# A change to a kernel

A Trainium2 kernel in raw Bass. Each change is traced through the code before it is run; then its result is given, and at the end why.

## The inputs

From the reference program:

~~~python
D_MODEL = 2048
BATCH = 1
SEQ = 512
DEPTH = 2
D_MIX = D_MODEL
SSD_WIDTH = D_MIX // 2
SSD_HEAD_DIM = 64
SSD_HEADS = SSD_WIDTH // SSD_HEAD_DIM
SSD_GROUPS = 2
SSD_STATE = 128
SSD_CONV = 4
SSD_CHUNK = 128
SSD_CONV_DIM = SSD_WIDTH + 2 * SSD_GROUPS * SSD_STATE
CFM_WIDTH = D_MIX // 4
CFM_KERNEL = 31
ATT_WIDTH = D_MIX // 4
ATT_HEAD_DIM = 64
ATT_V_DIM = 2 * ATT_HEAD_DIM
ATT_HEADS = ATT_WIDTH // ATT_V_DIM
Q_BLOCK = 128
ROPE_THETA = 10000.0
EPS = 1e-6
SPLIT_SIZES = (
    SSD_WIDTH,
    SSD_CONV_DIM,
    SSD_HEADS,
    CFM_WIDTH,
    CFM_WIDTH,
    CFM_WIDTH,
    ATT_HEADS * 2 * ATT_HEAD_DIM,
    ATT_HEADS * 2 * ATT_HEAD_DIM,
    ATT_HEADS * ATT_V_DIM,
    ATT_WIDTH,
)
D_IN = 6160
DEPTH_2 = 1
PLE_DIM = 256
ATT_HEADS_2 = 16
ATT_HD = 64
ATT_W = ATT_HEADS_2 * ATT_HD
ROT_DIM = ATT_HD // 4
ROPE_THETA_2 = 500000.0
DILATION_CFG = ((128, 1), (512, 4), (2048, 16))
HG_HEADS = 8
HG_DK = 128
HG_DV = 128
HG_W = HG_HEADS * HG_DV
HG_CHUNK = 64
def setup_inputs(seed=0):
    out = dict(first_inputs(seed))
    for name, value in second_inputs(seed + 1).items():
        if name != "x":
            out[name + "_2"] = value
    return out
def setup_inputs(seed=0):
    import zlib
    import numpy as np
    out = dict(_drawn_inputs(seed))
    spreads = {}
    factors = {'norm_w': 3.254,
     'ssd_conv_b': 3.446,
     'ssd_norm_w': 5.198,
     'cfm_conv_b': 8.0,
     'cfm_ln_w': 8.0,
     'cfm_ln_b': 8.0,
     'att_q_norm_w': 8.0,
     'att_k_norm_w': 8.0,
     'att_lambda_q1': 2.686,
     'att_lambda_k1': 4.326,
     'att_lambda_q2': 5.711,
     'att_lambda_k2': 8.0,
     'att_subln_w': 8.0,
     'lb_fwd_2': 64.0,
     'lb_bwd_2': 64.0,
     'ssd_d': 8.0,
     'g_pre_2': 5.572,
     'g_post_2': 8.0,
     'g_hg_2': 8.0,
     'g_ple_2': 7.817}
    for name, (base, spread) in spreads.items():
        noise = np.random.default_rng([zlib.crc32(name.encode()), seed]).standard_normal(out[name].shape)
        drawn = base * np.exp(spread * noise) if base else spread * noise
        out[name] = __import__('jax').numpy.asarray(drawn.astype(out[name].dtype))
    for name, factor in factors.items():
        out[name] = (out[name] * factor).astype(out[name].dtype)
    return out
~~~

## The kernel

This version passes the check below. Parts that the changes do not touch are left out, as marked.

~~~python
import math
from contextlib import ExitStack
import numpy as np
import concourse.bass as bass
from concourse import mybir
F32 = mybir.dt.float32
F32R = mybir.dt.float32r
I32 = mybir.dt.int32
ALU = mybir.AluOpType
ACT = mybir.ActivationFunctionType
AX = mybir.AxisListType
P = 128
T = 512
D = 2048
KT = D // P
NC = T // P
DEPTH = 2
EPS = 1e-6
SSD_W, SSD_H, SSD_HD = 1024, 16, 64
# ... lines 20 to 28 left out
def _columns(spec):
    at, out = 0, {}
    for name, n in spec:
        out[name] = at
        at += n
    return out, at
PAR1, NPAR1 = _columns([
# ... lines 36 to 42 stand in the diff
NLEV = 6 * 4 * 32
LEVELS = (16, 8, 4, 2, 1, 0)
TWO_PI = 2.0 * math.pi
LOG_FLOOR = -64.0 * math.log(2.0)
PI_PARTS = (6.28125, 0.00193023681640625, 5.066394805908203e-06)
PI_PARTS = PI_PARTS + (TWO_PI - sum(PI_PARTS),)
class Signal:
    def __init__(self, sem, when, step):
        self.sem, self.step, self.value, self.when = sem, step, 0, when
    def inc(self, *event):
        self.value += self.step
        if event:
            self.when[event] = self.value
        return self.sem, self.step
    def mark(self, *event):
        self.when[event] = self.value
    def at(self, *event):
        return self.sem, self.when.get(event, 1)
    def now(self):
        return self.sem, self.value
# ... lines 63 to 65 left out
class Signals:
    def __init__(self, ctx, nc, when):
        def signal(name, step=1):
            return Signal(ctx.enter_context(nc.semaphore(f"s_{name}")), when.setdefault(name, {}), step)
        self.unit, self.pe, self.act, self.dve = signal("unit"), signal("pe"), signal("act"), signal("dve")
        self.hi, self.lo = signal("hi"), signal("lo")
        self.piece = [[signal(f"piece{b}{n}", 16) for n in range(PIECES)] for b in range(2)]
# ... lines 73 to 81 stand in the diff
    if h == 3:
        return [("az", l, 1), ("az", l, 2), ("az", l, 3)]
    return [("k", l, h + 1), ("v", l, h + 1), ("q", l, h + 2) if h < 2 else ("az", l, 0)]
def band_after(i):
    return ([(n, 2, i + 1) for n in ("bq", "bk", "bv", "bg")] if i < 7
# ... lines 87 to 89 left out
def _numbered():
    names = []
    for l in range(DEPTH):
# ... lines 93 to 100 left out
            names += att_after(l, h)
        names += [("wo", l, j) for j in range(KT)]
    for i in range(8):
        names += [(n, 2, i) for n in ("bq", "bk", "bv", "bg")]
# ... lines 105 to 111 stand in the diff
FIRST = {l: [("bc", l, v) for v in range(4)] for l in range(DEPTH)}
FIRST[2] = [(n, 2, 0) for n in ("bq", "bk", "bv", "bg")]
UNSCALED = [name for names in FIRST.values() for name in names]
BY_DVE = frozenset(u for name, u in UNIT.items() if (name[0] == "wo" and name[1] < DEPTH) or name in UNSCALED)
def _banks():
    bank, last, held = {}, {}, {}
    for name, u in UNIT.items():
# ... lines 119 to 124 left out
        elif name in UNSCALED and FIRST[l].index(name) >= 2:
            b = {2: 4, 3: 2}[FIRST[l].index(name)]
        bank[u], last[u], held[b] = b, held.get(b), u
# ... lines 128 to 138 left out
PIECES = 4
PIECE = KT * P // PIECES
CS16 = [slice(k * P, (k + 1) * P) for k in range(KT)]
M31 = CFM_K - 1
CS = [slice(c * P, (c + 1) * P) for c in range(NC)]
# ... lines 144 to 146 left out
def par2(m, name, j=0, n=1):
    return m.par2[:, PAR2[name] + j:PAR2[name] + j + n]
def gain(m, stage):
    return par1(m, "norm_w", 0, KT) if stage < DEPTH else par2(m, "g_pre", 0, KT)
def cols(t, table, name, n):
    return t[:, table[name]:table[name] + n]
def chunks(ap):
    return ap.rearrange("p (c n) -> p c n", n=P)
def flat(ap):
    return ap.rearrange("p a n -> p (a n)")
# ... lines 157 to 160 left out
        self.nc, self.at = nc, (nc.sbuf_base + 31) // 32 * 32
        big = self.tile
        self.xT = big("xT", [P, KT, T])
        self.y = self.xT
        self.h_hi, self.h_lo = big("h_hi", [P, KT, T], F32R), big("h_lo", [P, KT, T], F32R)
        self.w_raw = [big(f"w_raw{b}", [P, KT * P]) for b in range(2)]
        self.w_hi = [big(f"w_hi{b}", [P, KT * P], F32R) for b in range(2)]
        self.w_lo = [big(f"w_lo{b}", [P, KT * P], F32R) for b in range(2)]
        self.con = big("con", [P, NCON])
        self.ident, self.ones, self.tri = (cols(self.con, CON, n, P) for n in ("ident", "ones", "tri"))
        self.pick = cols(self.con, CON, "pick", SSD_H)
        self.sumsq, self.newton = big("sumsq", [P, T]), big("newton", [P, T])
        self.raw_m = [big(f"raw{n}", [P, MARGIN + T]) for n in range(5)]
        self.raw = [r[:, MARGIN:] for r in self.raw_m]
        self.par1, self.par2 = big("par1", [P, NPAR1]), big("par2", [P, NPAR2])
        self.rs_ssd = big("rs_ssd", [P, T])
        self.lqk, self.lam = big("lqk", [P, 2]), big("lam", [P, 4])
        self.lb, self.one_lb, self.less_lb = (big(n, [P, 2, 8]) for n in ("lb", "one_lb", "less_lb"))
        self.bank = [ctx.enter_context(nc.psum_tensor(f"bank{b}", [P, T], F32)) for b in range(8)]
        self.base = self.at
        self.at = SBUF_END - 4 * NCON1
# ... lines 182 to 186 left out
        self.rec, self.last = Recurrent(self), Last(self)
# ... lines 188 to 195 left out
        self.at = self.base
# ... lines 197 to 199 left out
        self.sq = [m.bank[b] for b in (4, 5, 6, 7)]
# ... lines 201 to 204 left out
        self.rs, self.tmp, self.root = m.rs_ssd, m.raw[4], m.bank[6]
# ... lines 206 to 217 left out
        m.at = m.norm.end
# ... lines 219 to 222 left out
        self.parts = m.raw[3]
# ... lines 224 to 230 left out
        self.mu, self.rs, self.tmp = t("mu"), t("rs"), t("tmp")
# ... lines 232 to 240 left out
        m.at = m.cfm.uc_end
        self.wT = [t(f"wT{b}", [P, NC, P]) for b in range(2)]
        m.at = m.cfm.end
# ... lines 244 to 252 left out
        self.sq = [m.bank[2 + b] for b in range(2)]
# ... lines 254 to 260 left out
        m.at = m.norm.end
# ... lines 262 to 269 left out
class Recurrent:
    def __init__(self, m):
# ... lines 272 to 277 left out
        m.at = m.band.low_end
        self.gx = t("gx", [P, 2, T])
        assert m.at <= m.norm.end
        m.at = m.norm.end
# ... lines 282 to 287 left out
        self.diag = weights[:, :].rearrange("p (c n) -> p c n", n=T + P)
        assert m.at >= m.band.end
        self.cum, self.gz = t("cum", [P, 2, NC, P + 1]), t("gz")
class Last:
# ... lines 292 to 315 stand in the diff
    t, bank = nc.tensor, m.bank
    pe, act, dve = s.pe, s.act, s.dve
    def leave(*name):
        pe.mark("fence", *name)
    def begin(u):
        if LAST[u] is not None:
            t.wait_ge(*(dve if LAST[u] in BY_DVE else act).at("evac", LAST[u]))
    def tiles(u, lo, hi):
        b = u % 2
        for k in range(lo, hi):
            if k % (KT // PIECES) == 0:
                t.wait_ge(*s.lo.at(u, k // (KT // PIECES)))
# ... lines 328 to 333 left out
    def unit(name, part=0, parts=1):
        u, size = UNIT[name], KT // parts
        if part == 0:
            begin(u)
        tiles(u, part * size, part * size + size)
# ... lines 339 to 341 left out
    def behind(names, stage, lo, hi, free=None):
        us = [UNIT[name] for name in names]
        if lo == 0:
            for u in us:
                begin(u)
        for k in range(lo, hi):
            if stage is not None:
                t.wait_ge(*dve.at("h_lo", stage, k))
            for u in us:
                mm = tiles(u, k, k + 1)
            if k < KT - 1 and (free is not None or k % 4 == 3):
                mm.then_inc(*pe.inc("free", free, k))
            if k < KT - 1 and k % 4 == 3:
                pe.mark("piece", us[0], k // 4)
    def mean_square(*name):
        t.matmul(bank[2][:, :], m.ones, m.sumsq[:, :], start=True, stop=True).then_inc(*pe.inc("ms", *name))
    def first_pair():
        behind(FIRST[0][0:2], ("raw", 0), 0, KT)
    def norm(stage):
        behind(FIRST[stage][0:2], ("raw", stage), 0, 4)
        t.wait_ge(*dve.at("sumsq", stage - 1, KT - 1))
        mean_square("norm", stage)
        behind(FIRST[stage][0:2], ("raw", stage), 4, KT)
    def ssd(l):
        q = m.ssd
        t.wait_ge(*s.wd.at(l))
        for k in range(0, KT, 4):
            if l == 0 and k == 8:
                t.wait_ge(*s.con.at("con"))
                t.wait_ge(*dve.at("sumsq", "x", KT - 1))
# ... lines 372 to 377 left out
        t.wait_ge(*dve.at("ms", "norm", l))
        behind(FIRST[l][2:4], None, 0, 2, l)
        t.wait_ge(*act.at("dt_parts", l))
        t.matmul(bank[3][0:SSD_H, :], m.pick, q.parts[:, :], start=True, stop=True).then_inc(*pe.inc("dt", l))
        behind(FIRST[l][2:4], None, 2, 4, l)
        t.wait_ge(*dve.at("lqk", l))
        t.matmul(bank[5][:, 0:2], m.ones[0:64, :], m.lqk[0:64, :], start=True, stop=True).then_inc(*pe.inc("lam", l))
# ... lines 385 to 511 left out
    def attention(l):
# ... lines 513 to 524 left out
        def turn(h, qb):
            n = 4 * h + qb
            ps = (bank[3], bank[7])[qb % 2]
# ... lines 528 to 677 left out
    def recurrent():
# ... lines 679 to 722 left out
        def finish(j):
            t.wait_ge(*act.at("osq", 3, j))
            t.matmul(bank[7][:, :], m.ones, q.th[0][:, :], start=True, stop=True).then_inc(*pe.inc("ms", "rec", j))
        def freeing(name, part):
# ... lines 727 to 730 left out
            mm.then_inc(*pe.inc("read", 2, part))
# ... lines 732 to 756 left out
        gate, pair = ("hg", 2, 7), (("wo", 2, 0), ("wo", 2, 1))
        def keep_running(n):
            spare = bank[BANK[UNIT["hg", 2, 6]]]
            t.wait_ge(*act.at("evac", UNIT["hg", 2, 6]))
# ... lines 761 to 779 left out
        behind(pair, ("out", 2), 0, 4)
        combine(7)
        behind(pair, ("out", 2), 4, 6)
        finish(7)
        behind(pair, ("out", 2), 6, KT)
# ... lines 785 to 849 stand in the diff
            norm(l)
        ssd(l)
        conformer(l)
        attention(l)
# ... lines 854 to 858 left out
def scalar_engine(nc, io, m, s):
    a, bank = nc.scalar, m.bank
# ... lines 861 to 865 left out
    def evac(name, dst):
# ... lines 867 to 869 left out
        a.activation(dst, bank[BANK[u]][:, :], ACT.Copy).then_inc(*act.inc("evac", u))
    def rstd(dst, tmp, *name):
        a.wait_ge(*dve.at("ms", *name))
        a.wait_ge(*act.now())
        a.activation(dst, tmp, ACT.Abs_reciprocal_sqrt).then_inc(*act.inc("rs", *name))
    def silu_parts(src, half, th, *name):
        a.wait_ge(*act.now())
        a.activation(half, src, ACT.Copy, scale=0.5).then_inc(*act.inc())
        a.wait_ge(*act.now())
        a.activation(th, src, ACT.Tanh, scale=0.5).then_inc(*act.inc("silu", *name))
    def keep_x(stage, j):
        if j % 4 == 3:
            at = slice(j - 3, j + 1)
            a.dma_start(io["xs"][at, :, :].rearrange("a p n -> p a n"), m.xT[:, at, :]).then_inc(*s.xs.inc("x", stage))
    def fetch_x(stage):
        for n in range(4):
            at = slice(4 * n, 4 * n + 4)
            a.wait_ge(*dve.at("h_lo", ("out", stage), 4 * n + 3))
            kept = io["x"] if stage == 0 else io["xs"]
            a.dma_start(m.xT[:, at, :], kept[at, :, :].rearrange("a p n -> p a n")).then_inc(*s.xr[n].inc(stage))
    def round_y(stage, lo, hi):
        a.wait_ge(*act.now())
        a.activation(flat(m.h_hi[:, lo:hi, :]), flat(m.y[:, lo:hi, :]), ACT.Copy).then_inc(*act.inc("h_hi", stage, lo))
    def raw_hi(stage, j, src):
        a.wait_ge(*act.now())
        a.activation(m.h_hi[:, j, :], src, ACT.Copy, scale=gain(m, stage)[:, j:j + 1]).then_inc(*act.inc("h_hi", ("raw", stage), j))
    def first_pair():
        q = m.first
        a.dma_start(m.par1[:, :], io["par1"][0, :, :]).then_inc(*s.par.inc(0))
        a.wait_ge(*dve.at("zeroed"))
        a.activation(m.newton[:, 0:1], m.sumsq[:, 0:1], ACT.Square).then_inc(*act.inc())
        a.wait_ge(*s.par.at(0))
        def square(n):
            if n >= 4:
                a.wait_ge(*dve.at("sumsq", "x", n - 4))
            a.wait_ge(*act.now())
            a.activation(q.sq[n % 4][:, :], m.xT[:, n, :], ACT.Square).then_inc(*act.inc("squared", n))
        for n in range(KT):
# ... lines 908 to 910 left out
            if n == 2:
                a.dma_start(m.con[:, :], io["con"]).then_inc(*s.con.inc("con"))
            if n == 6:
                a.dma_start(m.ssd.wd[:, :, :], io["wdt"][0, :, :, :]).then_inc(*s.wd.inc(0))
# ... lines 915 to 918 left out
        a.dma_start(m.con1[:, :], io["con1"]).then_inc(*s.con1.inc("con1"))
# ... lines 920 to 942 left out
        a.activation(z, z, ACT.Exp, scale=-1.0).then_inc(*act.inc("dt_z", l))
# ... lines 944 to 1044 left out
    def conformer(l):
        q = m.cfm
        fence("cfm", l)
        def gate(c):
            a.wait_ge(*act.at("evac", UNIT["g", l, c]))
            if c:
                a.wait_ge(*dve.at("up", l, c - 1))
            a.wait_ge(*act.now())
            a.activation(q.th[:, :], m.raw[1], ACT.Tanh, scale=0.5).then_inc(*act.inc())
            a.wait_ge(*act.now())
            a.activation(q.tmp[:, :], m.raw[0], ACT.Copy, scale=0.5).then_inc(*act.inc("gate", l, c))
# ... lines 1056 to 1073 left out
        sq = (q.th, q.tmp)
# ... lines 1075 to 1087 left out
        for p in range(2):
# ... lines 1089 to 1094 left out
            a.activation(flat(q.th4[:, 2 * p:2 * p + 2, :]), flat(q.uc[:, 2 * p:2 * p + 2, :]), ACT.Tanh,
                         scale=0.5).then_inc(*act.inc("uth", l, p))
# ... lines 1097 to 1114 left out
        for at in (0, 64):
            for dst, src in ((at, at + 32), (at + 32, at)):
                a.dma_start(q.tq[n][dst:dst + 32, :], q.uq[n][src:src + 32, :]).then_inc(*s.half[n].inc("att", l, h))
    def attention(l):
# ... lines 1119 to 1124 left out
        def gate(h):
            if h >= 2:
                a.wait_ge(*dve.at("gated", l, h - 2))
            a.wait_ge(*act.now())
            a.activation(q.tq[h % 2][:, :], m.raw[(3, 0, 1, 2)[h]], ACT.Tanh, scale=0.5).then_inc(*act.inc("silu", "az", l, h))
        def scores(h, qb):
# ... lines 1131 to 1133 left out
            for c in range(2):
                a.wait_ge(*act.now())
                a.activation(q.sc[b][c][:, 0:w], q.sc[b][c][:, 0:w], ACT.Exp, scale=0.125, bias=sm[:, 2 + c:3 + c],
                             accum_out=sm[:, 4 + c:5 + c]).then_inc(*act.inc("exp", l, n))
# ... lines 1138 to 1251 left out
    def banded():
# ... lines 1253 to 1287 left out
        def scores(n):
            sm, sc = q.sm[n % 2], q.sc[n % 2]
            a.wait_ge(*dve.at("max", 2, n))
            for hh in range(2):
                a.wait_ge(*act.now())
                a.activation(sc[hh][:, :], sc[hh][:, :], ACT.Exp, scale=0.125, bias=sm[:, 2 + hh:3 + hh],
                             accum_out=sm[:, 4 + hh:5 + hh]).then_inc(*act.inc("exp", 2, n))
# ... lines 1295 to 1325 left out
    def recurrent():
# ... lines 1327 to 1382 left out
        def output(j):
            a.wait_ge(*pe.at("o", 3, j))
            a.wait_ge(*act.now())
            a.activation(m.y[:, 8 + j, :], bank[2][:, :], ACT.Copy).then_inc(*act.inc("oT", 3, j))
# ... lines 1387 to 1389 left out
            a.activation(q.th[0][:, :], m.y[:, 8 + j, :], ACT.Square).then_inc(*act.inc("osq", 3, j))
        def rstd_ln(j):
            a.wait_ge(*dve.at("ms", "rec", j))
            a.wait_ge(*act.now())
            a.activation(q.th[0][:, :], q.th[1][:, :], ACT.Ln).then_inc(*act.inc())
        def rstd_exp(j):
            a.wait_ge(*act.now())
            a.activation(q.th[0][:, :], q.th[0][:, :], ACT.Exp, scale=-0.5).then_inc(*act.inc("rs", "rec", j))
# ... lines 1398 to 1449 left out
        a.wait_ge(*dve.at("gated", 3, 6))
        round_y(stage, 12, KT - 1)
        rstd(q.th[0][:, :], q.th[1][:, :], "rec", 7)
        a.wait_ge(*dve.at("gated", 3, 7))
        round_y(stage, KT - 1, KT)
        fetch_x(2)
# ... lines 1456 to 1472 stand in the diff
            a.activation(m.h_hi[:, j, :], m.xT[:, j, :], ACT.Copy).then_inc(*act.inc("h_hi", "post", j))
        def turned_x(j):
# ... lines 1475 to 1493 stand in the diff
            if j >= 2:
                a.wait_ge(*dve.at("sumsq", 2, j - 2))
            a.wait_ge(*act.now())
            a.activation(q.sq[j % 2][:, :], bank[BANK[u]][:, :], ACT.Square).then_inc(*act.inc("zsq", j))
            a.wait_ge(*act.now())
            a.activation(q.z[:, j, :], bank[BANK[u]][:, :], ACT.Copy, scale=par2(m, "g_post", j)).then_inc(*act.inc("evac", u))
# ... lines 1500 to 1549 stand in the diff
        conformer(l)
        attention(l)
        out_product(l)
    banded()
    recurrent()
    last()
def vector_engine(nc, m, s):
    v, bank = nc.vector, m.bank
# ... lines 1558 to 1562 left out
    def rstd_sum(tmp, src, scale, *name):
        v.wait_ge(*dve.now())
        v.tensor_scalar(tmp, src, scale, EPS, ALU.mult, ALU.add).then_inc(*dve.inc("ms", *name))
    def rstd(dst, tmp, *name):
        v.wait_ge(*act.at("rs", *name))
        v.wait_ge(*dve.now())
        v.tensor_tensor(m.newton[:, :], dst, dst, ALU.mult).then_inc(*dve.inc())
        v.wait_ge(*dve.now())
        v.scalar_tensor_tensor(m.newton[:, :], m.newton[:, :], -0.5, tmp, ALU.mult, ALU.mult).then_inc(*dve.inc())
        v.wait_ge(*dve.now())
        v.scalar_tensor_tensor(dst, m.newton[:, :], 1.5, dst, ALU.add, ALU.mult).then_inc(*dve.inc("rstd", *name))
        v.wait_ge(*dve.now())
    def add_square(sq, *name):
        v.wait_ge(*dve.now())
        v.tensor_tensor(m.sumsq[:, :], m.sumsq[:, :], sq, ALU.add).then_inc(*dve.inc(*name))
    def zero_sumsq():
        v.wait_ge(*dve.now())
        v.memset(m.sumsq[:, :], 0.0).then_inc(*dve.inc())
# ... lines 1581 to 1584 left out
    def low(stage, j, src):
        v.wait_ge(*act.at("h_hi", stage, j))
        v.wait_ge(*dve.now())
        v.tensor_tensor(m.h_lo[:, j, :], src, m.h_hi[:, j, :].bitcast(F32), ALU.subtract).then_inc(
            *dve.inc("h_lo", stage, j))
    def low_flat(stage, lo, hi, y=m.y, rounded=None):
        v.wait_ge(*act.at("h_hi", stage, lo if rounded is None else rounded))
        v.wait_ge(*dve.now())
        v.tensor_tensor(flat(m.h_lo[:, lo:hi, :]), flat(y[:, lo:hi, :]), flat(m.h_hi[:, lo:hi, :]).bitcast(F32), ALU.subtract).then_inc(
# ... lines 1594 to 1596 left out
    def first_pair():
        q = m.first
        v.memset(m.sumsq[:, :], 0.0).then_inc(*dve.inc("zeroed"))
# ... lines 1600 to 1612 left out
    def raw_low(stage, j):
        v.wait_ge(*act.at("h_hi", ("raw", stage), j))
        v.wait_ge(*dve.now())
        v.scalar_tensor_tensor(m.h_lo[:, j, :], m.xT[:, j, :], gain(m, stage)[:, j:j + 1], m.h_hi[:, j, :].bitcast(F32), ALU.mult,
                               ALU.subtract).then_inc(*dve.inc("h_lo", ("raw", stage), j))
    def root(stage):
# ... lines 1619 to 1642 left out
            v.tensor_tensor(m.raw[n], bank[BANK[u]][:, :], m.norm.rs[:, :], ALU.mult).then_inc(*dve.inc("evac", u))
# ... lines 1644 to 1807 left out
        for n, at in enumerate(order):
# ... lines 1809 to 1823 left out
    def conformer(l):
# ... lines 1825 to 1860 left out
        sq = (q.th, q.tmp)
# ... lines 1862 to 1907 left out
    def attention(l):
# ... lines 1909 to 1941 left out
        def gate(h):
            y, b = m.y[:, 12 + h, :], h % 2
            v.wait_ge(*act.at("silu", "az", l, h))
            v.wait_ge(*dve.now())
            v.scalar_tensor_tensor(q.uq[b][:, :], q.tq[b][:, :], 1.0, m.raw[(3, 0, 1, 2)[h]], ALU.add, ALU.mult).then_inc(
                *dve.inc())
            v.wait_ge(*dve.now())
            v.scalar_tensor_tensor(y, y, 0.5, q.uq[b][:, :], ALU.mult, ALU.mult).then_inc(*dve.inc("gated", l, h))
# ... lines 1950 to 1997 left out
            v.tensor_tensor(m.xT[:, j, :], bank[BANK[u]][:, :], m.xT[:, j, :], ALU.add).then_inc(*dve.inc("evac", u))
# ... lines 1999 to 2033 left out
        inc, exc = slice(1, P + 1), slice(0, P)
# ... lines 2035 to 2081 left out
        for part in PI_PARTS:
# ... lines 2083 to 2139 left out
    def recurrent():
# ... lines 2141 to 2174 left out
        def blocks(j):
# ... lines 2176 to 2184 left out
            v.tensor_reduce(q.near[:, :], q.small[:, :, :].rearrange("p l x -> p x l"), AX.X, ALU.add).then_inc(*dve.inc("near", j))
        def mean(j):
            v.wait_ge(*pe.at("ms", "rec", j))
            rstd_sum(q.th[1][:, :], bank[7][:, :], 0.25 / P, "rec", j)
        def finish(j):
# ... lines 2190 to 2192 left out
            v.scalar_tensor_tensor(y, y, par2(m, "g_hg"), q.th[0][:, :], ALU.mult, ALU.mult).then_inc(*dve.inc("o", 3, j))
        def open_gate(j):
            rec_twice_silu(q.gz[:, :], m.raw[4], m.sumsq[:, :], "hg", j)
        def gate(j):
            y = m.y[:, 8 + j, :]
            v.wait_ge(*dve.now())
            v.scalar_tensor_tensor(y, y, 0.25, q.gz[:, :], ALU.mult, ALU.mult).then_inc(*dve.inc("gated", 3, j))
# ... lines 2200 to 2246 left out
        gate(7)
        low(stage, KT - 1, m.y[:, KT - 1, :])
    def last():
        q = m.last
        fence("last")
        zero_sumsq()
# ... lines 2253 to 2296 stand in the diff
        conformer(l)
        attention(l)
        out_product(l)
    banded()
    recurrent()
    last()
def pool_engine(nc, m, s):
    g = nc.gpsimd
    def split(u, n):
        b, part = u % 2, slice(n * PIECE, (n + 1) * PIECE)
        g.tensor_scalar(m.w_hi[b][:, part], m.w_raw[b][:, part], 1.0, 1.0, ALU.mult, ALU.mult).then_inc(*s.hi.inc(u, n))
        g.wait_ge(*s.hi.at(u, n))
        g.tensor_tensor(m.w_lo[b][:, part], m.w_raw[b][:, part], m.w_hi[b][:, part].bitcast(F32), ALU.subtract).then_inc(
# ... lines 2310 to 2315 left out
    while u < N_UNITS:
# ... lines 2317 to 2320 left out
        for n in range(PIECES):
            if behind_pair and n < PIECES - 1:
                g.wait_ge(*s.pe.at("piece", u - 2, n))
            elif u - 1 in OUT_PAIR and n < PIECES - 1:
                g.wait_ge(*s.pe.at("read", OUT_PAIR[u - 1], n))
            elif n == 0 or behind_pair or u - 1 in OUT_PAIR:
                g.wait_ge(*s.unit.at(us[-1] - 2))
# ... lines 2328 to 2333 stand in the diff
        nc.sync.dma_start(m.xT[:, lo:hi, :], io["x"][lo:hi, :, :].rearrange("a p n -> p a n")).then_inc(*s.x[b].inc("x"))
    def pieces(n):
        for u in range(2):
            at = slice(n * PIECE, (n + 1) * PIECE)
            nc.sync.dma_start(m.w_raw[u][:, at], io["wall"][u, :, at]).then_inc(*s.piece[u][n].inc("w"))
# ... lines 2339 to 2346 left out
    pieces(3)
    for u in range(2, N_UNITS):
        b = u % 2
        nc.sync.wait_ge(*s.lo.at(u - 2, PIECES - 1))
# ... lines 2351 to 2357 stand in the diff
    with ExitStack() as ctx:
        m, s = Memory(ctx, nc), Signals(ctx, nc, when)
        sync_engine(nc, io, m, s)
        pool_engine(nc, m, s)
        tensor_engine(nc, m, s)
        scalar_engine(nc, io, m, s)
        vector_engine(nc, m, s)
def _constants():
# ... lines 2366 to 2386 left out
    for h in LEVELS:
        m = (s == t) if h == 0 else ((s // (2 * h) == t // (2 * h)) & (s // h != t // h))
        lev.append(np.tile(m.astype(f), (1, 4)))
# ... lines 2390 to 2396 left out
def _units(w):
    k, n = w.shape
    return w.reshape(KT, P, n // P, P).transpose(2, 1, 0, 3).reshape(n // P, P, KT * P)
def _layout(a):
    f = np.float32
    parts = []
    for l in range(DEPTH):
# ... lines 2404 to 2414 left out
        for h in range(4):
            parts += [four[n][j:j + 1] for n, _, j in att_after(l, h)]
        parts.append(_units(a["w_out"][l]))
    w = a["w_in_2"][0]
    nine = [_units(w[:, 1024 * n:1024 * (n + 1)]) for n in range(9)]
    for j in range(8):
        parts += [s[j:j + 1] for s in nine[:4]]
    of = {"hq": nine[4], "hf": nine[5], "hb": nine[6], "hv": nine[7], "hg": nine[8]}
# ... lines 2423 to 2429 stand in the diff
        wdt[l, :, :, 0:SSD_H] = a["w_in"][l][:, COL_DT:COL_DT + SSD_H].reshape(KT, P, SSD_H).transpose(1, 0, 2)
    cols = lambda v: v.reshape(-1, P).T
    par1 = np.zeros((DEPTH, P, NPAR1), f)
    for l in range(DEPTH):
        def put(name, v):
            par1[l, :v.shape[0], PAR1[name]:PAR1[name] + v.shape[1]] = v
        put("norm_w", cols(a["norm_w"][l]))
# ... lines 2437 to 2444 left out
        put("qn", np.tile(a["att_q_norm_w"][l], 2)[:, None])
        put("kn", np.tile(a["att_k_norm_w"][l], 2)[:, None])
        put("subln", a["att_subln_w"][l][:, None])
        put("dt_bias", a["ssd_dt_bias"][l][:, None])
        put("a_log", a["ssd_a_log"][l][:, None])
        put("lq", np.stack([a["att_lambda_q1"][l], a["att_lambda_q2"][l]], 1))
        put("lk", np.stack([a["att_lambda_k1"][l], a["att_lambda_k2"][l]], 1))
# ... lines 2452 to 2462 stand in the diff
    a = {n: np.asarray(v) for n, v in inputs.items()}
    a["lbf"], a["lbb"] = a["lb_fwd_2"], a["lb_bwd_2"]
    arrays = {n: np.ascontiguousarray(v) for n, v in _layout(a).items()}
    def program(when):
        nc = bacc.Bacc("TRN2", target_bir_lowering=False, num_devices=1, dynamic_dma_scratch_size=1024)
        io = {n: nc.dram_tensor(f"in_{n}", v.shape, mybir.dt.from_np(v.dtype), kind="ExternalInput").ap()
              for n, v in arrays.items()}
        io["out"] = nc.dram_tensor("out", (T, D), F32, kind="ExternalOutput").ap()
        io["xs"] = nc.dram_tensor("x_scratch", (KT, P, T), F32).ap()
        io["acs"] = nc.dram_tensor("acs_scratch", (SSD_H, T), F32).ap()
# ... lines 2473 to 2479 left out
~~~

## The check

Each version is built for the chip and then run in the instruction-level simulator with its race detector on. The run must end, and the outputs must be finite and agree with the reference within bounds. A version can fail by a data race, a semaphore race, a deadlock, NaN or inf, wrong values, a read of memory that it has not written, or a refusal by the build. The simulator fills memory that was never written with NaN and refuses most reads of bytes that still belong to an earlier tile. The race detector takes semaphore waits and drains, with what follows from them, as order. Queue order serves between TensorE's matmuls and transposes, except in the row-tile case below; on another engine it does not order a compute instruction's write after an earlier compute instruction's read, whatever the distance. It also counts as data races, when nothing orders them, two engines on one PSUM bank and 32-partition quadrant, reads included; two matmuls from different row tiles of one tiling mode into one bank and quadrant; and two Pool instructions in which different Q7 cores both read or both write the same 16 partitions, the cores being counted from each operand's start partition. A wait on an engine's compute instruction covers its earlier compute instructions. Most reads of SBUF or PSUM bytes last written under another tensor's name are refused, padding included.

## Change 1, to the kernel above

~~~diff
--- before.py
+++ after.py
@@ -36,7 +36,7 @@
     ("norm_w", KT), ("conv_w", N_CONV * SSD_K), ("conv_b", N_CONV), ("d", 8), ("ssd_norm_w", 8),
     ("cfm_w", 4 * CFM_K), ("cfm_b", 4), ("ln_w", 4), ("ln_b", 4), ("qn", 1), ("kn", 1), ("subln", 1),
     ("dt_bias", 1), ("a_log", 1), ("lq", 2), ("lk", 2), ("lam_init", 1), ("one_minus", 1)])
-PAR2, NPAR2 = _columns([("g_pre", KT), ("g_post", KT), ("g_ple", KT), ("g_hg", 1), ("lbf", 16), ("lbb", 16)])
+PAR2, NPAR2 = _columns([("g_pre", KT), ("g_post", KT), ("g_hg", 1), ("lbf", 16), ("lbb", 16)])
 CON, NCON = _columns([("ident", P), ("ones", P), ("tri", P), ("pick", SSD_H)])
 CON1, NCON1 = _columns([("blk", P), ("cos", T), ("sin", T), ("causal", T)])
 CON2, NCON2 = _columns([("band", 896), ("inv", 1)])
@@ -73,9 +73,10 @@
         self.half = [signal(f"half{n}", 16) for n in "qk"]
         self.raw = [signal(f"raw{b}", 16) for b in range(2)]
         self.con, self.con1, self.par, self.wd, self.pos, self.p = (signal(n, 16) for n in ("con", "con1", "par", "wd", "pos", "p"))
+        self.gple, self.pool = signal("gple", 16), signal("pool")
         self.par2 = signal("par2", 16)
         self.acs, self.abc, self.xs = (signal(n, 16) for n in ("acs", "abc", "xs"))
-        self.wpp, self.out = ([signal(f"{n}{b}", 16) for b in range(2)] for n in ("wpp", "out"))
+        self.out = [signal(f"out{b}", 16) for b in range(2)]
         self.x = [signal(f"x{b}", 16) for b in range(len(X_PARTS))]
         self.xr = [signal(f"xr{b}", 16) for b in range(4)]
 def att_after(l, h):
@@ -105,7 +106,7 @@
     names += [(n, 2, 0) for n in ("hf", "hb", "hq", "hv")]
     for j in range(8):
         names += rec_after(j)
-    names += [("wo", 2, j) for j in range(KT)] + [("pg", 2, j) for j in range(KT)]
+    names += [("wo", 2, j) for j in range(KT)] + [("e", 2, n) for n in range(2)] + [("pg", 2, j) for j in range(KT)]
     return {name: u for u, name in enumerate(names)}
 UNIT = _numbered()
 N_UNITS = len(UNIT)
@@ -292,24 +293,26 @@
     def __init__(self, m):
         t = m.stage("last")
         self.z = t("z", [P, KT, T])
-        self.yo = t("yo", [P, 4, T])
+        self.phi, self.plo = (t(n, [P, 2, T], F32R) for n in ("phi", "plo"))
+        top = m.at
+        m.at -= 16 * T
+        self.gple = t("gple", [P, 4, T])
+        assert m.at == top
         self.early = t("early", [P, 8, T])
-        self.pin = self.early[:, 0:4, 0:2 * P]
-        self.rs, self.tmp = t("rs"), m.raw[4]
-        self.sums, self.root, self.step = (t(n, [P, 2 * NC]) for n in ("sums", "root", "step"))
+        self.rs, self.tmp, self.post = t("rs"), m.raw[4], m.bank[2]
+        self.sums, self.root, self.step = t("sums", [P, NC, NC]), t("root", [P, NC]), t("step", [P, 2 * NC])
+        self.part, self.power = t("part", [P, NC]), t("power", [P, 1])
         self.sq = [m.bank[4 + b] for b in range(2)]
-        self.pT = m.raw[0:2]
-        self.w = [self.yo[:, 2 * b:2 * b + 2, :] for b in range(2)]
-        self.gate = [self.yo[:, b, :] for b in range(2)]
-        self.gained = [self.yo[:, 2 + b, :] for b in range(2)]
-        self.e = [self.early[:, j, :] for j in range(8)] + [self.z[:, 3, :], m.raw[2], m.raw[3], self.z[:, 7, :]]
-        self.e += [m.rs_ssd[:, :], m.newton[:, :], m.raw[4], self.rs[:, :]]
-    def turned(self, j):
-        return self.z[:, j // 4:KT:4, j % 4 * P:j % 4 * P + P]
+        self.junk = m.bank[3]
+        self.p = m.raw[0:2]
+        self.e = [self.early[:, j, :] for j in range(8)] + m.raw[0:4] + [m.rs_ssd[:, :], self.rs[:, :], m.raw[4], m.newton[:, :]]
 EARLY_BANK = (3, 6, 7)
-FREED_BY = {8: 3, 11: 7, 13: 0, 14: 0, 15: KT - 1}
-def product_bank(j):
-    return EARLY_BANK[j % 3] if j < 8 else 2 + j % 2
+GATE_BANK = (0, 1, 4, 5)
+SCRATCH_E = 13
+def gate_done(s, n, c):
+    return s.unit.at(UNIT["pg", 2, 4 * n + 3]) if c == NC - 1 else s.pe.at("gate", n, c)
+def product_done(s, j):
+    return s.unit.at(UNIT["e", 2, j // 8]) if j % 8 == 7 else s.pe.at("e", j)
 def ssd_after(l, i):
     return [(n, l, j) for j in (i + 1, i + 5) for n in ("x", "z")] if i < 3 else [("a", l, 0), ("g", l, 0)]
 def tensor_engine(nc, m, s):
@@ -785,65 +788,59 @@
     def last():
         q = m.last
         leave("last")
-        for j in range(2, 8):
-            unit(("wo", 2, j))
-        t.wait_ge(*s.p.at("p"))
-        for k in range(2):
-            for c in range(NC):
-                mm = t.transpose(bank[2 + k][:, CS[c]], q.pin[:, c, CS[k]], m.ident)
-            mm.then_inc(*pe.inc("pt", k))
-        for j in range(8, KT):
+        for j in range(2, KT):
             unit(("wo", 2, j))
         def product(j):
-            bk = product_bank(j)
-            if j % 4 == 0:
-                t.wait_ge(*s.wpp[j // 4 % 2].at(j // 4))
+            u, n, c, ps = UNIT["e", 2, j // 8], j // 4, j % 4, bank[EARLY_BANK[j % 3]]
             if j == 0:
-                t.wait_ge(*act.at("pT", 1))
+                t.wait_ge(*dve.at("p_lo"))
             elif j < 3:
                 t.wait_ge(*act.at("evac", UNIT["wo", 2, 13 + j]))
-            elif j == 8:
-                t.wait_ge(*dve.at("ms", "post"))
             else:
-                t.wait_ge(*act.at("e", j - 2 if j > 9 else j - 3))
+                t.wait_ge(*act.at("e", j - 3))
+            if c == 0:
+                t.wait_ge(*s.lo.at(u, 2 * (n % 2) + 1))
             for k in range(2):
-                mm = t.matmul(bank[bk][:, :], q.w[j // 4 % 2][:, k, CS[j % 4]], q.pT[k], start=(k == 0), stop=(k == 1))
-            mm.then_inc(*pe.inc("wpp", j))
+                at = slice((2 * (n % 2) + k) * T, (2 * (n % 2) + k) * T + T)
+                for h, w in ((q.phi, m.w_lo[u % 2]), (q.plo, m.w_hi[u % 2]), (q.phi, m.w_hi[u % 2])):
+                    mm = t.matmul(ps[:, :], h[:, k, CS[c]], w[:, at], start=(k == 0 and w is m.w_lo[u % 2]),
+                                  stop=(k == 1 and h is q.phi and w is m.w_hi[u % 2]))
+            mm.then_inc(*(s.unit.inc(u) if j % 8 == 7 else pe.inc("e", j)))
+        def gate_part(n, v, r, c):
+            u, k = UNIT["pg", 2, 4 * n + v], 4 * v + r
+            at = slice(r * T, r * T + T)
+            for h, w in ((m.h_hi, m.w_lo[u % 2]), (m.h_lo, m.w_hi[u % 2]), (m.h_hi, m.w_hi[u % 2])):
+                mm = t.matmul(bank[GATE_BANK[c]][:, :], h[:, k, CS[c]], w[:, at], start=(k == 0 and w is m.w_lo[u % 2]),
+                              stop=(k == KT - 1 and h is m.h_hi and w is m.w_hi[u % 2]))
+            if c == NC - 1 and r == 3:
+                mm.then_inc(*s.unit.inc(u))
+            elif k == KT - 1:
+                mm.then_inc(*pe.inc("gate", n, c))
         def turn_back(k):
-            t.wait_ge(*(act.at("turned", "x", k - 2) if k >= 2 else act.at("e", 7 - 2 * k)))
+            t.wait_ge(*(act.at("turned", "x", k - 2) if k >= 2 else act.at("e", 13 + k)))
             for c in range(NC):
                 mm = t.transpose(bank[6 + k % 2][:, CS[c]], m.xT[:, k, CS[c]], m.ident)
             mm.then_inc(*pe.inc("turned", "x", k))
-        def turn_gated(j):
-            t.wait_ge(*act.at("gained", j))
-            if j < 2:
-                t.wait_ge(*act.at("turned", "x", KT - 2 + j))
-            else:
-                t.wait_ge(*act.at("turned", "z", j - 2))
-            for c in range(NC):
-                mm = t.transpose(bank[6 + j % 2][:, CS[c]], q.gained[j % 2][:, CS[c]], m.ident)
-            mm.then_inc(*pe.inc("turned", "z", j))
         product(0)
         product(1)
         t.wait_ge(*dve.at("sumsq", 2, KT - 1))
         mean_square("post")
-        for j in range(2, 8):
+        for j in range(2, KT):
             product(j)
         for k in range(KT):
-            behind((("pg", 2, 0), ("pg", 2, 1)), "post", k, k + 1)
+            t.wait_ge(*s.lo.at(UNIT["pg", 2, k // 4], k % 4))
+            t.wait_ge(*dve.at("h_lo", "post", k))
+            for c in range(NC):
+                gate_part(0, k // 4, k % 4, c)
             turn_back(k)
-            if k % 2:
-                product(8 + k // 2)
-        for j in range(2, KT):
-            unit(("pg", 2, j), 0, 2)
-            turn_gated(j - 2)
-            unit(("pg", 2, j), 1, 2)
-        turn_gated(KT - 2)
-        t.wait_ge(*dve.at("sumsq", 3, KT - 1))
-        for c in range(NC):
-            mm = t.matmul(bank[2][:, 2 * c:2 * c + 2], m.sumsq[:, CS[c]], m.ones[:, 0:2], start=True, stop=True)
-        mm.then_inc(*pe.inc("ms", "ple"))
-        turn_gated(KT - 1)
+        for n in range(1, NC):
+            for v in range(NC):
+                t.wait_ge(*s.lo.at(UNIT["pg", 2, 4 * n + v], PIECES - 1))
+                for c in range(NC):
+                    if v == 0:
+                        t.wait_ge(*dve.at("product", n - 1, c))
+                    for r in range(4):
+                        gate_part(n, v, r, c)
     first_pair()
     for l in range(DEPTH):
         if l:
@@ -1456,17 +1453,16 @@
     def last():
         q = m.last
         fence("last")
-        a.dma_start(q.pin, io["p"].rearrange("(c p) d -> p c d", p=P)).then_inc(*s.p.inc("p"))
-        def load_wpp(n):
-            a.dma_start(q.w[n % 2], io["wpp"][:, :, n * T:(n + 1) * T]).then_inc(*s.wpp[n % 2].inc(n))
+        for k in range(2):
+            a.dma_start(q.p[k], io["p"][k, :, :]).then_inc(*s.p.inc("p"))
         def root_table():
             a.activation(q.step[:, :], m.ones[:, 0:2 * NC], ACT.Abs_reciprocal_sqrt).then_inc(*act.inc())
         def keep_product(j):
-            a.wait_ge(*pe.at("wpp", j))
-            if j in FREED_BY:
-                a.wait_ge(*dve.at("x", FREED_BY[j]))
-            a.wait_ge(*act.now())
-            a.activation(q.e[j], bank[product_bank(j)][:, :], ACT.Copy).then_inc(*act.inc("e", j))
+            a.wait_ge(*product_done(s, j))
+            if j >= SCRATCH_E:
+                a.wait_ge(*dve.at("x", 0))
+            a.wait_ge(*act.now())
+            a.activation(q.e[j], bank[EARLY_BANK[j % 3]][:, :], ACT.Copy).then_inc(*act.inc("e", j))
         def post_hi(j):
             a.wait_ge(*dve.at("x", j))
             a.wait_ge(*act.now())
@@ -1475,19 +1471,24 @@
             a.wait_ge(*pe.at("turned", "x", j))
             a.wait_ge(*act.now())
             a.activation(m.xT[:, j, :], bank[6 + j % 2][:, :], ACT.Copy).then_inc(*act.inc("turned", "x", j))
-        def turned_z(j):
-            a.wait_ge(*pe.at("turned", "z", j))
-            a.wait_ge(*act.now())
-            a.activation(q.turned(j), chunks(bank[6 + j % 2][:, :]), ACT.Copy).then_inc(*act.inc("turned", "z", j))
-        load_wpp(0)
-        load_wpp(1)
+        def gate(n, c):
+            a.wait_ge(*gate_done(s, n, c))
+            a.wait_ge(*act.now())
+            a.activation(bank[GATE_BANK[c]][:, :], bank[GATE_BANK[c]][:, :], ACT.Sigmoid).then_inc(*act.inc("gate", n, c))
+            a.wait_ge(*dve.at("product", n, c))
+            a.wait_ge(*act.now())
+            a.activation(q.junk[:, :], q.e[4 * n + c], ACT.Square, accum_out=q.sums[:, c, n:n + 1]).then_inc(*act.inc("psq", n, c))
+        def rooted(c):
+            a.wait_ge(*s.pool.at("root", c))
+            a.wait_ge(*act.now())
+            a.activation(q.z[:, 4 * c + 3, :], q.z[:, 4 * c + 3, :], ACT.Copy, scale=q.root[:, c:c + 1]).then_inc(*act.inc("rooted", c))
         for j in range(KT):
             u = UNIT["wo", 2, j]
             if j == 8:
+                a.wait_ge(*s.p.at("p"))
                 for k in range(2):
-                    a.wait_ge(*pe.at("pt", k))
                     a.wait_ge(*act.now())
-                    a.activation(q.pT[k], bank[2 + k][:, :], ACT.Copy).then_inc(*act.inc("pT", k))
+                    a.activation(q.phi[:, k, :], q.p[k], ACT.Copy).then_inc(*act.inc("p_hi"))
             if j == KT - 1:
                 root_table()
             a.wait_ge(*s.unit.at(u))
@@ -1500,50 +1501,42 @@
         keep_product(0)
         keep_product(1)
         rstd(q.rs[:, :], q.tmp, "post")
-        keep_product(2)
-        keep_product(3)
-        load_wpp(2)
+        for j in range(2, 8):
+            keep_product(j)
         post_hi(0)
-        keep_product(4)
+        keep_product(8)
         post_hi(1)
-        keep_product(5)
-        keep_product(6)
+        keep_product(9)
+        keep_product(10)
         post_hi(2)
-        keep_product(7)
-        load_wpp(3)
-        for j in range(3, KT):
-            post_hi(j)
-            turned_x(j - 3)
-            if j % 2 == 0:
-                keep_product(6 + j // 2)
-        turned_x(KT - 3)
-        turned_x(KT - 2)
-        keep_product(KT - 2)
-        turned_x(KT - 1)
-        keep_product(KT - 1)
-        for j in range(KT):
-            b, u = j % 2, UNIT["pg", 2, j]
-            if j >= 3:
-                turned_z(j - 3)
-            if j >= 2:
-                a.wait_ge(*dve.at("gated", j - 2))
-            a.wait_ge(*s.unit.at(u))
-            a.wait_ge(*act.now())
-            a.activation(q.gate[b], bank[u % 2][:, :], ACT.Sigmoid).then_inc(*act.inc("evac", u))
-            a.wait_ge(*dve.at("gated", j))
-            if j >= 2:
-                a.wait_ge(*dve.at("sumsq", 3, j - 2))
-            a.wait_ge(*act.now())
-            a.activation(q.sq[b][:, :], q.e[j], ACT.Square).then_inc(*act.inc("psq", j))
-            if j >= 2:
-                a.wait_ge(*pe.at("turned", "z", j - 2))
-            a.wait_ge(*act.now())
-            a.activation(q.gained[b], q.e[j], ACT.Copy, scale=par2(m, "g_ple", j)).then_inc(*act.inc("gained", j))
-        turned_z(KT - 3)
-        root_table()
-        rstd(q.root[:, :], q.sums[:, :], "ple")
-        turned_z(KT - 2)
-        turned_z(KT - 1)
+        keep_product(11)
+        keep_product(12)
+        post_hi(3)
+        keep_product(13)
+        keep_product(14)
+        post_hi(4)
+        keep_product(15)
+        a.dma_start(flat(q.gple[:, :, :]), io["gple"].partition_broadcast(P)).then_inc(*s.gple.inc("gple"))
+        post_hi(5)
+        post_hi(6)
+        for k in range(7, KT):
+            turned_x(k - 7)
+            post_hi(k)
+        a.wait_ge(*act.now())
+        a.activation(q.step[:, :], m.ones[:, 0:2 * NC], ACT.Sigmoid).then_inc(*act.inc())
+        for k in range(KT - 7, KT):
+            turned_x(k)
+        for n in range(NC - 1):
+            for c in range(NC):
+                gate(n, c)
+        gate(NC - 1, 0)
+        gate(NC - 1, 1)
+        rooted(0)
+        gate(NC - 1, 2)
+        rooted(1)
+        gate(NC - 1, 3)
+        rooted(2)
+        rooted(3)
     first_pair()
     for l in range(DEPTH):
         ssd(l)
@@ -2253,44 +2246,61 @@
         for j in range(KT):
             v.wait_ge(*act.at("zsq", j))
             add_square(q.sq[j % 2][:, :], "sumsq", 2, j)
+            if j == 8:
+                v.wait_ge(*act.at("p_hi"))
+                for k in range(2):
+                    v.wait_ge(*dve.now())
+                    v.tensor_tensor(q.plo[:, k, :], q.p[k], q.phi[:, k, :].bitcast(F32), ALU.subtract).then_inc(*dve.inc("p_lo"))
         v.wait_ge(*pe.at("ms", "post"))
         rstd_sum(q.tmp, bank[2][:, :], 1.0 / D, "post")
-        rstd(q.rs[:, :], q.tmp, "post")
+        v.wait_ge(*act.at("rs", "post"))
+        v.wait_ge(*dve.now())
+        v.tensor_tensor(m.newton[:, :], q.rs[:, :], q.rs[:, :], ALU.mult).then_inc(*dve.inc())
+        v.wait_ge(*dve.now())
+        v.scalar_tensor_tensor(m.newton[:, :], m.newton[:, :], -0.5, q.tmp, ALU.mult, ALU.mult).then_inc(*dve.inc())
+        v.wait_ge(*dve.now())
+        v.scalar_tensor_tensor(q.post[:, :], m.newton[:, :], 1.5, q.rs[:, :], ALU.add, ALU.mult).then_inc(*dve.inc())
         for j in range(KT + 1):
             if j < KT:
                 v.wait_ge(*act.at("evac", UNIT["wo", 2, j]))
                 v.wait_ge(*dve.now())
-                v.tensor_tensor(q.z[:, j, :], q.z[:, j, :], q.rs[:, :], ALU.mult).then_inc(*dve.inc())
+                v.tensor_tensor(q.z[:, j, :], q.z[:, j, :], q.post[:, :], ALU.mult).then_inc(*dve.inc())
                 if j % 4 == 0:
                     v.wait_ge(*s.xr[j // 4].at(2))
                 v.wait_ge(*dve.now())
                 v.tensor_tensor(m.xT[:, j, :], m.xT[:, j, :], q.z[:, j, :], ALU.add).then_inc(*dve.inc("x", j))
             if j:
                 low("post", j - 1, m.xT[:, j - 1, :])
-        v.wait_ge(*pe.at("ms", "post"))
-        zero_sumsq()
-        for j in range(KT):
-            v.wait_ge(*act.at("evac", UNIT["pg", 2, j]))
-            v.wait_ge(*act.at("e", j))
-            v.wait_ge(*dve.now())
-            v.tensor_tensor(q.e[j], q.gate[j % 2], q.e[j], ALU.mult).then_inc(*dve.inc("gated", j))
-            v.wait_ge(*act.at("psq", j))
-            add_square(q.sq[j % 2][:, :], "sumsq", 3, j)
-        v.wait_ge(*pe.at("ms", "ple"))
-        rstd_sum(q.sums[:, :], bank[2][:, 0:2 * NC], 1.0 / D, "ple")
-        v.wait_ge(*act.at("rs", "ple"))
-        v.wait_ge(*dve.now())
-        v.tensor_tensor(q.step[:, :], q.root[:, :], q.root[:, :], ALU.mult).then_inc(*dve.inc())
-        v.wait_ge(*dve.now())
-        v.scalar_tensor_tensor(q.step[:, :], q.step[:, :], -0.5, q.sums[:, :], ALU.mult, ALU.mult).then_inc(*dve.inc())
-        v.wait_ge(*dve.now())
-        v.scalar_tensor_tensor(q.root[:, :], q.step[:, :], 1.5, q.root[:, :], ALU.add, ALU.mult).then_inc(*dve.inc())
-        v.wait_ge(*act.at("turned", "z", KT - 1))
-        for c in range(NC):
-            row, x = flat(q.z[:, 4 * c:4 * c + 4, :]), m.xT[:, :, CS[c]]
-            v.wait_ge(*dve.now())
-            v.scalar_tensor_tensor(chunks(row), chunks(row), q.root[:, 2 * c:2 * c + 1], x, ALU.mult, ALU.add).then_inc(
-                *dve.inc("final", c))
+        def gated(n, c):
+            v.wait_ge(*act.at("gate", n, c))
+            v.wait_ge(*act.at("e", 4 * n + c))
+            v.wait_ge(*dve.now())
+            v.tensor_tensor(q.e[4 * n + c], bank[GATE_BANK[c]][:, :], q.e[4 * n + c], ALU.mult).then_inc(*dve.inc("product", n, c))
+        def gained(n, c):
+            v.wait_ge(*s.gple.at("gple"))
+            v.wait_ge(*dve.now())
+            v.tensor_tensor(q.z[:, 4 * c + n, :], q.e[4 * n + c], q.gple[:, n, :], ALU.mult).then_inc(*dve.inc())
+        def final(c):
+            row, x = flat(q.z[:, 4 * c:4 * c + 3, :]), m.xT[:, 0:12, CS[c]]
+            v.wait_ge(*s.pool.at("root", c))
+            v.wait_ge(*act.at("turned", "x", KT - 1))
+            v.wait_ge(*dve.now())
+            v.scalar_tensor_tensor(chunks(row), chunks(row), q.root[:, c:c + 1], x, ALU.mult, ALU.add).then_inc(*dve.inc("final", c))
+        for n in range(NC - 1):
+            for c in range(NC):
+                gated(n, c)
+                gained(n, c)
+        v.wait_ge(*act.at("psq", NC - 2, NC - 1))
+        v.wait_ge(*dve.now())
+        v.tensor_reduce(q.part[:, :], q.sums[:, :, 0:3], AX.X, ALU.add).then_inc(*dve.inc("part"))
+        gated(NC - 1, 0)
+        gated(NC - 1, 1)
+        final(0)
+        gated(NC - 1, 2)
+        final(1)
+        gated(NC - 1, 3)
+        final(2)
+        final(3)
     first_pair()
     for l in range(DEPTH):
         ssd(l)
@@ -2328,6 +2338,27 @@
             for b in us:
                 split(b, n)
         u += len(us)
+    q, n = m.last, NC - 1
+    def add(c):
+        g.wait_ge(*s.act.at("rooted", c))
+        g.wait_ge(*s.act.at("turned", "x", KT - 1))
+        row = chunks(q.z[:, 4 * c + n, :])
+        g.tensor_tensor(row, row, m.xT[:, 12:16, CS[c]], ALU.add).then_inc(*s.pool.inc("final", c))
+    g.memset(q.power[:, :], -0.5).then_inc(*s.pool.inc())
+    g.wait_ge(*s.pool.now())
+    g.wait_ge(*s.gple.at("gple"))
+    for c in range(NC):
+        g.wait_ge(*s.dve.at("product", n, c))
+        g.tensor_tensor(q.z[:, 4 * c + n, :], q.e[4 * n + c], q.gple[:, n, :], ALU.mult).then_inc(*s.pool.inc("gained", c))
+        g.wait_ge(*s.act.at("psq", n, c))
+        g.tensor_scalar(q.root[:, c:c + 1], q.sums[:, c, n:n + 1], q.part[:, c:c + 1], 1.0 / D, ALU.add, ALU.mult).then_inc(*s.pool.inc())
+        g.wait_ge(*s.pool.now())
+        g.tensor_scalar(q.root[:, c:c + 1], q.root[:, c:c + 1], EPS, None, ALU.add).then_inc(*s.pool.inc())
+        g.wait_ge(*s.pool.now())
+        g.tensor_tensor(q.root[:, c:c + 1], q.root[:, c:c + 1], q.power[:, :], ALU.pow).then_inc(*s.pool.inc("root", c))
+        if c:
+            add(c - 1)
+    add(n)
 def sync_engine(nc, io, m, s):
     def x_part(b):
         lo, hi = X_PARTS[b]
@@ -2351,7 +2382,9 @@
         nc.sync.dma_start(m.w_raw[b][:, :], io["wall"][u, :, :]).then_inc(*s.raw[b].inc(u))
     for c in range(NC):
         nc.sync.wait_ge(*s.dve.at("final", c))
-        nc.sync.dma_start(io["out"][CS[c], :], flat(m.last.z[:, 4 * c:4 * c + 4, :])).then_inc(*s.out[c % 2].inc(c))
+        nc.sync.dma_start(io["out"][CS[c], 0:3 * T], flat(m.last.z[:, 4 * c:4 * c + 3, :])).then_inc(*s.out[0].inc(c))
+        nc.sync.wait_ge(*s.pool.at("final", c))
+        nc.sync.dma_start(io["out"][CS[c], 3 * T:], m.last.z[:, 4 * c + 3, :]).then_inc(*s.out[1].inc(c))
     for b in range(2):
         nc.sync.wait_ge(*s.out[b].now())
 def build(nc, io, when):
@@ -2423,7 +2456,9 @@
     parts += [of[n][0:1] for n in ("hf", "hb", "hq", "hv")]
     for j in range(8):
         parts += [of[n][k:k + 1] for n, _, k in rec_after(j)]
-    parts += [_units(a["w_out_2"][0]), _units(a["w_pg_2"][0])]
+    parts.append(_units(a["w_out_2"][0]))
+    parts.append(a["w_pp_2"][0].reshape(2, P, 2, 2, T).transpose(2, 1, 3, 0, 4).reshape(2, P, KT * P))
+    parts.append(a["w_pg_2"][0].reshape(4, 4, P, 4, T).transpose(3, 0, 2, 1, 4).reshape(KT, P, KT * P))
     wall = np.concatenate(parts, 0)
     wdt = np.zeros((DEPTH, P, KT, 32), f)
     for l in range(DEPTH):
@@ -2452,11 +2487,11 @@
         init = 0.8 - 0.6 * math.exp(-0.3 * l)
         put("lam_init", np.full((P, 1), init, f))
         put("one_minus", np.full((P, 1), 1.0 - init, f))
-    par2 = np.concatenate([cols(a[n][0]) for n in ("g_pre_2", "g_post_2", "g_ple_2", "g_hg_2")] +
+    par2 = np.concatenate([cols(a[n][0]) for n in ("g_pre_2", "g_post_2", "g_hg_2")] +
                           [a[n].reshape(2, 8, P).transpose(2, 0, 1).reshape(P, 16) for n in ("lbf", "lbb")], 1)
     con, con1, con2, con3 = _constants()
     return {"x": a["x"][0].T.reshape(KT, P, T), "wall": wall, "wdt": wdt, "par1": par1, "par2": par2, "con": con, "con1": con1, "con2": con2, "con3": con3,
-            "pos": a["positions_2"], "p": a["p_2"][0, 0], "wpp": a["w_pp_2"][0].reshape(2, P, D).transpose(1, 0, 2)}
+            "pos": a["positions_2"], "p": a["p_2"][0, 0].T.reshape(2, P, T), "gple": a["g_ple_2"][0]}
 def kernel(**inputs):
     import concourse.bacc as bacc
     from concourse.bass_utils import run_bass_kernel_spmd as run
~~~

### Trace

1. Hunks in order.
- PAR2: `g_ple` dropped. Signals: `gple` (16), `pool` (1) added, `wpp` gone, `out` regrouped.
- Names: two units `("e", 2, n)` between `wo` and `pg`.
- `Last`: `phi`, `plo` F32R, `gple` laid over both; `post` = bank 2, `junk` = bank 3, new `e` list, `sums` [P,4,4], `root`, `step`, `part`, `power`.
- TensorE: transposes of p removed; `product` reads split weights; `gate_part` fills banks 0, 1, 4, 5.
- ScalarE: p DMAs, `phi`, in-place Sigmoid, `psq`, `rooted`. VectorE: `plo`, bank 2, `gated`, `gained`, `final`.
- Pool: a tail with root and adds. Sync: output in two DMAs per chunk. Host: layouts of `w_pp`, `w_pg`, `p`, `gple`.

2. Overlay. `phi` and `plo` are 2*512*4 = 4096 bytes each, 8192 together. `m.at -= 16 * T` steps back 8192, and `gple` [P,4,T] is 8192, so `assert m.at == top` holds with 32-byte aligned sizes. Old `yo` was also 8192. The small tiles grow by about a hundred bytes while `par2` loses 64; no sum is needed.

3. Can the `gple` DMA overwrite operands still in use? It is issued after `keep_product(15)`, whose `product_done(s, 15)` waits on the unit count of `("e", 2, 1)`, incremented by the last product matmul. VectorE's read of `phi` precedes `p_lo`, which product 0 awaited. All readers of `phi` and `plo` are therefore finished. VectorE and Pool wait on `s.gple` before reading, so the bytes are read under the name that wrote them.

4. p path. Two DMAs bring `s.p` to 32 and `at("p")` records the last value, 32, so a partial count cannot pass. ScalarE writes `phi` at j = 8; VectorE waits `p_hi` (second increment) and writes `plo`; product 0 waits `p_lo` (second increment). The source raw[0:2] becomes e[8:10]; `keep_product(8)` follows product 8, after `p_lo`. The body of ScalarE's `fence("last")`, which guards the DMA into raw, is left out.

5. Product indices. j = 0: u = e0, n = 0, columns k*512, wait on piece 1. j = 6: n = 1, columns (2+k)*512, behind the wait on piece 3 at j = 4. j = 15: e1, n = 3, c = 3. Host `transpose(2, 1, 3, 0, 4)` gives (u, P, n%2, k, T), the same offsets. Output e[4n+c] has tokens of chunk c and columns of block n. Start is the first `w_lo` matmul at k = 0 and stop the last `w_hi` at k = 1.

6. Product banks 3, 6, 7 rotate. j = 3 waits e 0; j = 15 waits e 12. Banks 6 and 7 end with products 13 and 14, and `turn_back(0)`, `turn_back(1)` wait e 13 and e 14, which match. Bank 3 ends with product 15; `junk` is written later by the ScalarE that drained it, after `act.now()`.

7. Do scratch tiles serving as e race? e[13] = rs, e[14] = raw[4] = tmp, e[15] = newton. `if j >= SCRATCH_E: a.wait_ge(*dve.at("x", 0))` comes after VectorE's last read of all three, the write of `q.post`. e[12] is rs_ssd, as before.

8. Bank 2 as `post`. TensorE writes it in `mean_square`; VectorE reads it for tmp, then overwrites it with fp32 and multiplies z by it, one PSUM input per instruction. No product, gate or turn uses bank 2. PSUM fp32 writes from VectorE are legal.

9. Gate entry. `gate_part(0, ...)` waits `h_lo post 0`. That follows all 16 `add_square` reads of banks 4 and 5, and follows ScalarE's `rs post`, after the evacuation of wo 15. Banks 0, 1, 4, 5 are free.

10. Gate indices. `transpose(3, 0, 2, 1, 4)` gives (n, v, P, r, T): unit 4n+v, offset r*512, k = 4v+r. For n = 0, k = 5: unit pg 1, piece 1, c = 0..3. At r = 3, c = 3 the unit is incremented once; k = 15 with c < 3 increments `gate`. `gate_done` picks the unit of pg 4n+3 for c = 3. The n = 1 pass waits `product(0, c)` before reusing the bank; VectorE's product waits ScalarE's Sigmoid, so the bank has no other user.

11. Deadlock question around products and `post_hi`. ScalarE keeps 0..7 before post_hi(0); VectorE's x 0 and x 1 need only `rs post`. x 2 sits behind low 0, which post_hi(0) releases; x 3 behind low 1. post_hi(k) follows turned_x(k-7), which needs TensorE at k-7, which needs `h_lo` k-7. The chain always points backwards.

12. Tail order. VectorE: part, gated(3,0), gated(3,1), final(0). Pool c = 0 needs product(3,0) and psq(3,0), giving root 0. ScalarE rooted(0) waits that, then gate(3,2). VectorE's final(0) waits root 0, then gated(3,2). Pool c = 1 makes root 1 before add(0) waits rooted(0). At the end, rooted(3) needs root 3, which needs psq(3,3). No cycle.

13. Does Pool read `part` unsynchronised? It waits `product(3, c)`, and VectorE's `part` precedes gated(3,0), so the wait covers it. `part` itself waits psq(2,3); ScalarE writes sums column 3 only after product(3, c), so after `part`, and to other bytes.

14. z block 4c+3: Pool gained, then ScalarE after root c (later on Pool), then Pool add after rooted c, then DMA after pool final. VectorE touches only blocks 4c..4c+2. x index 12:16 is block 3 of xT after turning, and 0:12 the rest. The root is (sum+part)/D, plus EPS, to the power -0.5, with a wait between dependent Pool steps. All Pool operands are SBUF from partition 0. The Trainium skill does not say whether Pool takes `pow`.

15. Weight buffers. Units e and pg increment `s.unit` in order and the host list has the same order. Previously pg 0 and 1 went through `behind`, which marks `piece`; now no pg unit does. Does Pool still treat pg 2 as following a pair? `behind_pair` is set in left-out lines, so this cannot be settled; were it so, the wait would fall to a default of 1 and a race would follow.

16. Removed waits. `pT`, `wpp`, `turned z` and sumsq 3 go with the buffers they guarded; `sumsq` is not reused after `mean_square`.

17. Weighing: no printed line shows a fault. Residual risks are the unseen pairing on Pool and the `pow` instruction. The riskiest new access is `gple` over `phi`/`plo`, closed by `a.wait_ge(*product_done(s, j))` at j = 15. The forecast is that the version passes.

Verdict before the run: it passes the check (chance of passing: 75 in 100).

### Result

The version deadlocked.

~~~text
DeadlockException: Deadlock detected!
simulate(): machine quiescent with 13 timeline(s) still parked — deadlock:
  Core 0: ACT waits for DVE, DVE waits for ACT.
  Core 0: ACT is stuck at I-20155 (EventSemaphore, just before kernel.py:1050): s_dve (Sem103) is 277 and must be >= 278. DVE I-24632 (TensorScalarPtr, kernel.py:1826) would add 1, but comes 1 instruction after I-24631, where DVE is stuck; 1938 more instructions would add to it.
  Core 0: DVE is stuck at I-24631 (EventSemaphore, just before kernel.py:1826): s_act (Sem102) is 230 and must be >= 1441. ACT I-20156 (Activation, kernel.py:1050) would add 1, but comes 1 instruction after I-20155, where ACT is stuck; 1245 more instructions would add to it.
  Core 0: PL is stuc
~~~

## Trying a fix

In layer 0 of the conformer, ACT is stuck at the Tanh of `gate(c)` (line 1050) with s_dve at 277 of 278, likely `("up", 0, 0)`. DVE is stuck before line 1826 with s_act at 230 of 1441. That number belongs to the tail: ACT ends at 230 + 1 + 1245 = 1476. From the first gate Sigmoid on, `last()` adds 16 `gate`, 16 `psq` and 4 `rooted`, 36 in all, so that Sigmoid is increment 1441. Its new `act.inc("gate", n, c)` uses the key of the conformer's `act.inc("gate", l, c)`. `Signal.inc` keeps one value per key, the later one, so `("gate", 0, 0)` sends the conformer to the tail. The PL line is cut. The tail needs its own key at its increment and at the wait in `gated`. No other printed new key repeats an old one on its signal.

~~~diff
--- before.py
+++ after.py
@@ -1475,5 +1475,5 @@
             a.wait_ge(*gate_done(s, n, c))
             a.wait_ge(*act.now())
-            a.activation(bank[GATE_BANK[c]][:, :], bank[GATE_BANK[c]][:, :], ACT.Sigmoid).then_inc(*act.inc("gate", n, c))
+            a.activation(bank[GATE_BANK[c]][:, :], bank[GATE_BANK[c]][:, :], ACT.Sigmoid).then_inc(*act.inc("pgate", n, c))
             a.wait_ge(*dve.at("product", n, c))
             a.wait_ge(*act.now())
@@ -2273,5 +2273,5 @@
                 low("post", j - 1, m.xT[:, j - 1, :])
         def gated(n, c):
-            v.wait_ge(*act.at("gate", n, c))
+            v.wait_ge(*act.at("pgate", n, c))
             v.wait_ge(*act.at("e", 4 * n + c))
             v.wait_ge(*dve.now())
~~~

With `pgate` for the tail, the conformer's keys keep their own values for both layers, and `gated` still waits for its own Sigmoid. The counts and the memory stay as they are. Remaining risks lie behind this early stop: a like collision of `product` or the TensorE `gate` key with a left-out line, Pool's unseen pairing around pg 2, and the `pow` step. A pass is more likely than not. Chance of passing: 77 in 100.

The patched version passed the check.

The run confirms that a separate key for the tail's Sigmoid cures the deadlock; the patched version was not run on a chip. Only the name of one event changes, so no order is added and no part of the change is given up. The `up` event at DVE's 278 was a guess at a left-out line, marked likely. VectorE's wait before line 1826 is also in left-out lines; that its key is `("gate", 0, 0)` was inferred from the count 1441, and the run of the patch bears it out. TensorE's new `gate` key and the `product` key stayed as they were, and the run showed no clash on either.

## Why change 1 failed

A wait's count is looked up by event key when the program is built. `inc` runs `self.when[event] = self.value` and `at` reads `self.when.get(event, 1)`. `build` emits `scalar_engine` before `vector_engine`, so VectorE's early lookup gets the late value. Before the change the tail recorded its Sigmoid under `("evac", u)`, with its own unit number. The wait is in the program, so a chip would hang too (not run): the Trainium skill's page on hangs lists unsatisfiable semaphore waits.

The trace in hindsight. Step 12 closed with "No cycle" after ordering only the tail, and step 10 followed `gate_done` without asking whether "gate" was a fresh key. The comparison of new event names with existing ones on the same signal was missing. It was assumed that `act.at("gate", n, c)` and the Sigmoid's `inc` form a private pair, although the conformer's `inc` with the same name is printed. Its l takes 0 and 1, so the tail's n = 0 and n = 1 reach the entries of both layers.

Step 17's "no printed line shows a fault" is false for that reason. The doubts it kept are also in the patched version: Pool's `ALU.pow` and the `behind_pair` question of step 15 are unchanged there, and neither failed in that run.

To carry over. When a change adds event names to a table in which a repeated key overwrites its value, compare each new key, with the range of its indices, against every existing key on the same signal, in earlier stages too.
